# A change to a kernel

A Trainium2 kernel in raw Bass. Each change is traced through the code before it is run; then its result is given, and at the end why.

## The inputs

From the reference program:

~~~python
D_MODEL = 1024
BATCH = 1
SEQ = 1024
DEPTH = 1
CTX_LEN = 256
GRID_W = 64
N_MOD = 6
EPS = 1e-6
GLA_HEADS = 4
GLA_DK = 64
GLA_DV = 128
GLA_LR = 16
GLA_TAU = 16.0
GLA_CHUNK = 64
ML_HEADS = 4
ML_DH = 128
ML_CHUNK = 64
CONV_K = 3
N_GROUPS = 4
EXP_PER_GROUP = 8
N_EXPERTS = N_GROUPS * EXP_PER_GROUP
TOP_K = 2
D_EXPERT = 512
MOE_BLOCK = 128
GLA_QK_W = GLA_HEADS * GLA_DK
GLA_V_W = GLA_HEADS * GLA_DV
ML_W = ML_HEADS * ML_DH
MIX_W = GLA_V_W + ML_W
IN_SPLITS = (GLA_QK_W, GLA_QK_W, GLA_V_W, GLA_V_W, 2 * GLA_LR, 2 * ML_W, ML_W, ML_W, 2 * ML_HEADS, 2 * ML_HEADS)
IN_W = sum(IN_SPLITS)
MIX_WIDTH = 512
N_BRANCH = 4
MLA_HEADS = 8
QK_NOPE = 64
QK_ROPE = 32
V_HEAD = 64
Q_LORA = 384
KV_LORA = 256
ROPE_THETA = 10000.0
Q_BLOCK = 128
POOL_WINDOWS = (2, 4, 8, 16)
POOL_GROUP = MIX_WIDTH // 4
SSD_HEADS = 8
SSD_HEADDIM = 64
SSD_GROUPS = 2
SSD_STATE = 64
SSD_CHUNK = 128
CONV_WIDTH = 4
SSD_XBC = SSD_HEADS * SSD_HEADDIM + 2 * SSD_GROUPS * SSD_STATE
LRU_BLOCKS = 8
def setup_inputs(seed=0):
    out = dict(first_inputs(seed))
    for name, value in second_inputs(seed + 1).items():
        if name != "x":
            out[name + "_2"] = value
    return out
def setup_inputs(seed=0):
    import zlib
    import numpy as np
    out = dict(_drawn_inputs(seed))
    spreads = {}
    factors = {'ml_conv_b': 8.0,
     'ml_i_b': 8.0,
     'ml_norm_g': 3.014,
     'router_group_b': 3.49,
     'router_expert_b': 4.253,
     'q_norm_2': 8.0,
     'kv_norm_2': 8.0,
     'ssd_conv_b_2': 48.168,
     'ssd_d_2': 39.336,
     'lru_conv_b_2': 12.986,
     'lru_b_a_2': 200.0,
     'lru_b_i_2': 64.0,
     'g_ple_2': 200.0,
     'pool_scale_2': 5.961,
     'ssd_dt_bias_2': 64.0,
     'ssd_a_log_2': 8.0,
     'ssd_norm_2': 8.0,
     'lru_w_a_2': 2.925,
     'g_mlp_2': 3.628}
    for name, (base, spread) in spreads.items():
        noise = np.random.default_rng([zlib.crc32(name.encode()), seed]).standard_normal(out[name].shape)
        drawn = base * np.exp(spread * noise) if base else spread * noise
        out[name] = __import__('jax').numpy.asarray(drawn.astype(out[name].dtype))
    for name, factor in factors.items():
        out[name] = (out[name] * factor).astype(out[name].dtype)
    return out
~~~

## The kernel

This version passes the check below. Parts that the changes do not touch are left out, as marked.

~~~python
import math
from contextlib import ExitStack
import numpy as np
import concourse.bass as bass
from concourse import mybir
F32 = mybir.dt.float32
I32 = mybir.dt.int32
F32R = mybir.dt.float32r
U32 = mybir.dt.uint32
ALU = mybir.AluOpType
ACT = mybir.ActivationFunctionType
AX = mybir.AxisListType
P = 128
D = 1024
KD = D // P
SEQ, CTX = 1024, 256
TOT = CTX + SEQ
EPS = 1e-6
CH = 128
NCC, NCX = CTX // CH, SEQ // CH
NCH = NCC + NCX
GRID_W = 64
NEG = -1e30
BANK = 512
NE, NG, EG, DE = 32, 4, 8, 512
SLOT = 128
ALIGN = 256
NBLK = SEQ * 2 // SLOT + NE
class Stage:
    def __init__(self, nc, name, align=ALIGN):
        self.nc, self.name, self.stack, self.used, self.align = nc, name, ExitStack(), [], align
# ... lines 32 to 38 left out
    def sb(self, name, shape, dt=F32):
        return self.stack.enter_context(self.nc.sbuf_tensor(f"{self.name}_{name}", shape, dt, align_bytes=self.align if dt == F32R else 32))
    def ps(self, name, shape=(P, BANK)):
        return self.stack.enter_context(self.nc.psum_tensor(f"{self.name}_{name}", list(shape), F32))
    def sem(self, name):
        self.used.append(self.nc.alloc_semaphore(f"{self.name}_{name}"))
        return self.used[-1]
    def sems(self, name, n):
        return [self.sem(f"{name}{i}") for i in range(n)]
class Steps:
    def __init__(self, eng, sem, n=0):
        self.eng, self.sem, self.n = eng, sem, n
    def then(self, ins):
        ins.then_inc(self.sem, 1)
        self.n = self.n + 1
        self.eng.wait_ge(self.sem, self.n)
# ... lines 55 to 72 left out
        self.raw = [s.sb(f"raw{j}", [P, size]) for j in range(2)]
        self.high = [s.sb(f"high{j}", [P, size], F32R) for j in range(2)]
        self.low = [s.sb(f"low{j}", [P, size], F32R) for j in range(2)]
        self.one, self.filled = s.sb("one", [P, 1]), s.sem("filled")
        self.w_in, self.rounded, self.split, self.used = s.sems("w_in", 2), s.sem("rounded"), s.sems("split", 2), s.sems("used", 2)
# ... lines 78 to 102 left out
class Head:
    NT, SLABS, RING = 2 * KD, 4, 4
# ... lines 105 to 114 left out
        self.gain, self.shift = q.sb("gain", [P, 3, KD]), q.sb("shift", [P, 2, KD])
        self.pm, self.ps, self.slab = banks[0], banks[1:4], banks[4:8]
        self.x_in, self.w_in = s.sems("h_x_in", 3), s.sems("h_w_in", self.RING)
# ... lines 118 to 120 left out
        self.moved, self.turned = s.sem("h_moved"), s.sem("h_turned")
# ... lines 122 to 147 left out
        S = self.nc.scalar
# ... lines 149 to 216 left out
        V, st = self.nc.vector, Steps(dve, self.own)
        gain, shift, mod = self.gain, self.shift, self.mod
        def gather(i):
            a, m = self.ARRIVALS[i]
            for k in range(1, KD):
                dve.wait_ge(self.squared, i * KD + k + 1)
                if k > 1:
                    dve.wait_ge(self.gathered, i * (KD - 1) + k - 1)
                V.tensor_tensor(self.acc[:, a:a + m], self.acc[:, a:a + m], self.sq[k % 2][:, 0:m], ALU.add).then_inc(self.gathered, 1)
# ... lines 226 to 280 left out
class Inputs:
    def __init__(self, nc, s, A, R, hh, hl, banks):
        self.nc, self.A, self.R, self.h, self.banks = nc, A, R, (hh, hl), banks
# ... lines 284 to 286 left out
        self.raw, self.high, self.low = ([s.sb(f"{n}{j}", [P, D], dt) for j in range(2)] for n, dt in (("raw", F32), ("high", F32R), ("low", F32R)))
        self.one, self.ob = s.sb("one", [P, 1]), [s.sb(f"ob{j}", [P, BANK]) for j in range(3)]
        self.filled, self.begun, self.taken, self.rounded, self.turned, self.placed = (
            s.sem("z_" + n) for n in ("filled", "begun", "taken", "rounded", "turned", "placed"))
        self.w_in, self.split, self.used, self.stored = s.sems("w_in", 2), s.sems("split", 2), s.sems("used", 2), s.sems("z_stored", 3)
# ... lines 292 to 299 left out
        self.slot = {i: x % 3 for x, i in enumerate(sorted(self.rows + self.out))}
# ... lines 301 to 364 left out
    def rest(self, i):
        return self.A["ada_w"][Head.SLABS + i // 4][:, i % 4 * D:(i % 4 + 1) * D]
    def modulate(self, dve, count):
        for i in range(self.quarters, min(self.quarters + count, N_REST)):
            s = i // 4
            raw = self.spare_in(dve, "quarter", i)
# ... lines 371 to 398 left out
        S = self.nc.scalar
# ... lines 400 to 437 left out
class Embedding:
    UNITS = 2 * KD
    def __init__(self, nc, s, A, R, Z, hs, mem):
        self.nc, self.A, self.R, self.Z = nc, A, R, Z
        self.high, self.low = ([hs[:, x, k, 0:D] for k in range(4)] for x in range(2))
        self.rounded, self.split, self.made, self.taken = (s.sem("e_" + n) for n in ("rounded", "split", "made", "taken"))
# ... lines 444 to 450 left out
    def round(self, act):
        self.Z.arrived(act, len(self.Z.pieces) - 1)
        for i in range(4):
            raw = self.Z.spare_in(act, "part", i)
            self.nc.scalar.activation(self.high[i], raw[:], ACT.Copy).then_inc(self.rounded, 1)
    def halve(self, dve):
        for i in range(4):
            raw = self.Z.spare_in(dve, "part", i)
            dve.wait_ge(self.rounded, i + 1)
            self.nc.vector.tensor_tensor(self.low[i], raw[:], self.high[i].bitcast(F32), ALU.subtract).then_inc(self.split, 1)
    def multiply(self, pe, count):
        for m in range(self.multiplied, min(self.multiplied + count, self.UNITS)):
# ... lines 463 to 468 left out
            cut = slice(c * BANK, (c + 1) * BANK)
# ... lines 470 to 491 left out
class GridConv:
    TILES, QUERIES, ROWS = 8, 4, SEQ // GRID_W
    def __init__(self, nc, s, q, A, R, w, b):
        self.nc, self.A, self.R, self.w, self.b = nc, A, R, w, b
# ... lines 496 to 517 left out
        V, j, rows = self.nc.vector, n % 2, self.ROWS
        st = Steps(dve, self.own, self.steps)
# ... lines 520 to 535 left out
    def gate(self, act, n):
        act.wait_ge(self.summed, n + 1)
        cut = slice(0 if n >= self.QUERIES else CTX, TOT)
# ... lines 539 to 541 left out
class Linear:
# ... lines 543 to 547 left out
        self.nc, self.A, self.R, self.Z, self.pa, self.pk, self.pst, self.C = nc, A, R, Z, pa, pk, pst, C
# ... lines 549 to 579 left out
    def gates_vector(self, dve, C):
        V, st = self.nc.vector, Steps(dve, self.own)
# ... lines 582 to 586 left out
        for n in range(4):
# ... lines 588 to 605 left out
            first, rest = (slice(0, NCC), slice(NCC, NCH)) if d == 0 else (slice(NCC - 1, None, -1), slice(NCH - 1, NCC - 1, -1))
# ... lines 607 to 621 left out
        S, u = self.nc.scalar, self.u
# ... lines 623 to 627 left out
        S, g, u, f = self.nc.scalar, self.g, self.u, self.f
# ... lines 629 to 682 left out
        V = self.nc.vector
        st = Steps(dve, self.own, self.done + 3 * n)
# ... lines 685 to 726 left out
class Memory:
    W = ML_D + 1
    def __init__(self, nc, s, q, A, R, Z, banks, C, earlier):
        self.nc, self.A, self.R, self.Z, self.C, self.earlier = nc, A, R, Z, C, earlier
        self.X, self.Q, self.EQ, self.EX = banks[0:4:2], banks[1:4:2], banks[4], banks[5]
        self.banks = [banks[0], banks[1], banks[4]]
# ... lines 733 to 746 left out
        (self.zeroed, self.got, self.exped, self.rows, self.turned, self.own, self.read, self.k_in, self.queries_in, self.start, self.o_done, self.den_read, self.stepped, self.updated) = (
            s.sem("m_" + n) for n in ("zeroed", "got", "exped", "rows", "turned", "own", "read", "k_in", "queries_in", "start", "o_done", "den_read", "stepped", "updated"))
# ... lines 749 to 764 left out
        V, st = self.nc.vector, Steps(dve, self.own)
# ... lines 766 to 796 left out
        mend, before, kd = self.mend, self.mbefore, self.kd
# ... lines 798 to 808 left out
        S = self.nc.scalar
# ... lines 810 to 818 left out
        S = self.nc.scalar
# ... lines 820 to 850 left out
    def late(self, n, d):
# ... lines 852 to 913 left out
        S, i = self.nc.scalar, n - NCC
# ... lines 915 to 947 left out
    def vector(self, dve):
        V, H, W = self.nc.vector, ML_H, self.W
        heads = lambda x: x.rearrange("p (h t) -> p h t", h=H)
        three = lambda x: x[:, 0:3 * W].rearrange("p (h t) -> p h t", t=W)
        both = lambda x: x[:, 0:2 * W].rearrange("p (d t) -> p d t", t=W)
# ... lines 953 to 957 left out
        st = Steps(dve, self.own, self.steps)
# ... lines 959 to 963 left out
                V.tensor_tensor(self.arg[d][:], self.inter[d][i % 2][:], self.C["cut"][:, d].unsqueeze(1).broadcast_to([P, H, CH]), ALU.add).then_inc(self.masked[d], 1)
# ... lines 965 to 1022 left out
def first_scans(nc, A, R, mod, C):
    with Stage(nc, "zs", align=P) as s:
# ... lines 1025 to 1036 left out
        turned = [pst[:, 0], pst[:, 1]]
        lin_v = lin.v[:].rearrange("p c (h e) -> p c h e", h=GLA_H)
        with nc.Block() as block:
            @block.sync
            def _(sp):
# ... lines 1042 to 1069 left out
            def _(pool):
# ... lines 1071 to 1075 left out
            def _(pe):
# ... lines 1077 to 1104 left out
            def _(act):
# ... lines 1106 to 1147 left out
            def _(dve):
# ... lines 1149 to 1161 left out
class Bridge:
    H, NO, NW, NB, NT, NU = 8, 4, 3, 2, 3, 2 * KD
    def __init__(self, nc, A, R, C):
        self.nc, self.A, self.R, self.C, self.mod = nc, A, R, C, C["mod"]
    def overlay(self, t):
        self.out = [t.sb(f"out{j}", [P, 2, D]) for j in range(self.NO)]
# ... lines 1168 to 1179 stand in the diff
        self.topi, self.topf = s.sb("topi", [P, NCX, 8], U32), s.sb("topf", [P, NCX, 2])
# ... lines 1181 to 1190 stand in the diff
        self.wh, self.wl = ([s.sb(f"{n}{j}", [P, D], F32R) for j in range(self.NW)] for n in ("wh", "wl"))
        self.lt = s.sb("lt", [NG + NE, BANK])
        self.gm, self.gs, self.t8 = (s.sb(n, [P, NCX]) for n in ("gm", "gs", "t8"))
        self.x1 = [s.sb(f"x1{j}", [P, BANK]) for j in range(self.NT)]
        self.sqx, self.acc = s.sb("sqx", [P, BANK]), s.sb("acc", [P, BANK])
        self.w, self.rb = s.sb("w", [P, KD, NG + NE]), s.sb("rb", [P, NG + NE])
        self.gn, self.gain, self.rc, self.ss = s.sb("gn", [P, KD]), s.sb("gain", [P, 2, KD]), s.sb("rc", [P, NCX]), s.sb("ss", [P, NCX, self.H])
        self.ids, self.first, self.tokf = s.sb("ids", [P, NE]), s.sb("first", [P, NG]), s.sb("tokf", [P, NCX])
        self.bids, self.slot, self.sloti = s.sb("bids", [P, NBLK + 2]), s.sb("slot", [P, P]), s.sb("sloti", [P, P], I32)
        self.pt = [s.ps(f"pt{j}", [P, 2, BANK]) for j in range(2)]
        self.banks, self.lb, self.sm = [s.ps(f"b{j}") for j in range(self.NB)], s.ps("lb"), s.ps("sm")
        self.o_in, self.gate_in, self.w_in, self.x1_in, self.x1_out, self.row_out = (
            s.sems(n, k) for n, k in (("o_in", NCX), ("gate_in", 2), ("w_in", 2), ("x1_in", self.NT), ("x1_out", self.NT), ("row_out", 2)))
        (self.gn_in, self.g_in, self.added, self.squared, self.reduced, self.meant, self.rooted, self.inverted, self.normed, self.turned, self.silu,
         self.gained, self.gained_too, self.gated, self.rounded, self.left, self.w_high, self.split, self.used, self.x1_done, self.x1_sq, self.x1_gained,
         self.gathered, self.spread, self.shifted, self.biased, self.bias_read, self.logits, self.lt_done, self.summed, self.x_meant, self.x_rooted, self.x_inverted,
         self.l_turned, self.l_done, self.r_turned, self.r_moved, self.r_shifted, self.own, self.chosen, self.parted, self.soft, self.counted, self.noted, self.marked, self.listed,
         self.idx_out) = (s.sem(n) for n in (
# ... lines 1209 to 1217 left out
        A, R = self.A, self.R
# ... lines 1219 to 1281 left out
    def gpsimd(self, pool):
# ... lines 1283 to 1314 left out
        for b in range(2):
            pool.wait_ge(self.idx_out, b + 1)
            G.indirect_dma_start(out=self.rows_in[b][:], out_offset=None, in_=self.R["h2rows"],
                                 in_offset=bass.IndirectOffsetOnAxis(ap=self.idx[:, b:b + 1], axis=0)).then_inc(self.x_in[b], 16)
    def tensor(self, pe):
        T, C, mod = self.nc.tensor, self.C, self.mod
# ... lines 1321 to 1328 left out
        def unit(u):
# ... lines 1330 to 1336 left out
            cut, j = self.half(u // KD), u % self.NW
# ... lines 1338 to 1376 left out
        def count():
            pe.wait_ge(self.x1_done, self.NU - 1)
# ... lines 1379 to 1381 left out
            T.matmul(pos[:, 0:n], C["earlier"][:], flat(self.both), start=True, stop=False)
            T.matmul(pos[:, 0:n], C["ones"][:], flat(self.cum), start=False, stop=True).then_inc(self.counted, 1)
            pe.wait_ge(self.lt_done, 2)
            T.matmul(self.lb[:, 0:NE], C["ones"][:], self.cum[:, NCX - 1, :], start=True, stop=False)
            T.matmul(self.lb[:, 0:NE], C["ones"][:], self.both[:, NCX - 1, :], start=False, stop=True).then_inc(self.counted, 1)
        def listing(b):
            pe.wait_ge(self.marked, b + 1)
# ... lines 1389 to 1395 stand in the diff
        pe.wait_ge(self.g_in, 80)
        for k in range(KD):
            mm = T.matmul(self.banks[1][:, 0:E], mod[:, 3 * KD + k, 0:1].broadcast_to([P, P]), self.w[:, k, :], start=k == 0, stop=k == KD - 1)
        mm.then_inc(self.biased, 1)
# ... lines 1400 to 1423 left out
        rows(4)
        rows(5)
        rows(6)
        rows(7)
# ... lines 1428 to 1433 stand in the diff
            act.wait_ge(self.added, c + 1)
            S.activation(self.out[c % self.NO][:, 1], self.out[c % self.NO][:, 0], ACT.Square).then_inc(self.squared, 1)
        def gates(c, x):
            act.wait_ge(self.gate_in[x], 16 * (c + 1))
            S.activation(self.gate[:, 4 * x:4 * x + 4], self.gate[:, 4 * x:4 * x + 4], (ACT.Silu, ACT.Sigmoid)[x]).then_inc(self.silu, 1)
        def gains(c):
            act.wait_ge(self.gn_in, 16)
            act.wait_ge(self.silu, 2 * c + 2)
# ... lines 1442 to 1446 left out
        def round_(c):
            act.wait_ge(self.gated, c + 1)
            S.activation(self.mixh[:, :, c * CH:(c + 1) * CH], self.t[c % 2][:], ACT.Copy).then_inc(self.rounded, 1)
        def high(u):
            act.wait_ge(self.w_in[u % 2], 16 * (u // 2 + 1))
            if u >= self.NW:
                act.wait_ge(self.used, u - self.NW + 1)
            S.activation(self.wh[u % self.NW][:], self.wraw[u % 2][:], ACT.Copy).then_inc(self.w_high, 1)
# ... lines 1455 to 1539 left out
        for x in range(2):
            S.activation(self.shift[:, x * BANK:(x + 1) * BANK], self.pt[0][:, x], ACT.Copy).then_inc(self.shifted, 1)
# ... lines 1542 to 1556 left out
        taken(14)
        rows(3)
        taken(15)
        logits(1)
# ... lines 1561 to 1566 stand in the diff
        st = Steps(dve, self.own)
        heads = lambda x: x.rearrange("p (h e) -> p h e", h=H)
        def prologue():
            dve.wait_ge(self.g_in, 80)
            st.then(V.tensor_scalar(self.gain[:, 1, :], mod[:, 4 * KD:5 * KD, 0], 1.0, None, ALU.add))
            st.then(V.tensor_tensor(self.gain[:, 0, :], self.gain[:, 0, :], self.gain[:, 1, :], ALU.mult))
            st.then(V.tensor_scalar(self.first[:], self.ids[:, 0:NG], -1.0, float(NG), ALU.mult, ALU.add))
            dve.wait_ge(self.noted, 2)
            st.then(V.tensor_copy(self.tokf[:], self.tok[:, :, 0]))
            st.then(V.tensor_copy(self.slot[:], self.sloti[:]))
        def bias():
            dve.wait_ge(self.biased, 1)
            V.tensor_tensor(self.rb[:], self.banks[1][:, 0:NG + NE], self.rb[:], ALU.add).then_inc(self.bias_read, 1)
# ... lines 1580 to 1588 left out
        def norm(c):
# ... lines 1590 to 1592 left out
            V.tensor_tensor(heads(self.out[c % self.NO][:, 1]), heads(self.out[c % self.NO][:, 0]), self.ss[:, c].unsqueeze(2).broadcast_to([P, H, CH]), ALU.mult).then_inc(self.normed, 1)
        def gate(c):
# ... lines 1595 to 1597 left out
            if c >= 2:
                dve.wait_ge(self.left, c - 1)
            V.tensor_tensor(self.t[c % 2][:], self.pt[c % 2][:].rearrange("p b (n t) -> p (b n) t", t=CH), self.gate[:, :, c % 4 * CH:(c % 4 + 1) * CH], ALU.mult).then_inc(self.gated, 1)
        def low(c):
            at = slice(c * CH, (c + 1) * CH)
            dve.wait_ge(self.rounded, c + 1)
# ... lines 1604 to 1609 left out
        def gather(u):
            dve.wait_ge(self.x1_sq, u + 1)
            n = self.sums_up_to(u)
            if n > 1:
                dve.wait_ge(self.gathered, n - 1)
            V.tensor_tensor(self.acc[:], self.acc[:], self.sqx[:], ALU.add).then_inc(self.gathered, 1)
# ... lines 1616 to 1628 left out
        def choose(c):
            s = slice(4 * c, 4 * c + 4)
            gl, el = self.L[:, s, 0:NG], self.L[:, s, NG:NG + NE]
            oh, key, em, gm = self.oh[:, s], self.key[:, s], self.em[:, s], self.gm[:, s]
# ... lines 1633 to 1640 left out
            V.tensor_tensor(groups(em), groups(el), every(oh), ALU.mult).then_inc(self.own, 1)
# ... lines 1642 to 1655 left out
        def cumulate(c):
# ... lines 1657 to 1663 left out
            V.tensor_tensor(self.cum[:, last], self.cum[:, last - 1], self.both[:, last - 1], ALU.add).then_inc(self.chosen, 1)
        def soften(c):
            s = slice(4 * c, 4 * c + 4)
            V.tensor_tensor(self.e5[:, s, NG], self.top[:, s, 1], self.top[:, s, 0], ALU.subtract).then_inc(self.parted, 1)
            V.tensor_tensor(self.e5[:, s, 0:NG], self.L[:, s, 0:NG], self.gm[:, s].unsqueeze(2).broadcast_to([P, 4, NG]), ALU.subtract).then_inc(self.parted, 1)
        def weigh(c):
            s, wt = slice(4 * c, 4 * c + 4), self.C["wt"]
            dve.wait_ge(self.soft, c + 1)
            st.then(V.tensor_reduce(self.gs[:, s], self.e5[:, s, 0:NG], AX.X, ALU.add))
            st.then(V.tensor_scalar(self.t8[:, s], self.e5[:, s, NG], 1.0, None, ALU.add))
            st.then(V.tensor_tensor(self.gs[:, s], self.gs[:, s], self.t8[:, s], ALU.mult))
            st.then(V.reciprocal(wt[:, s, 0], self.gs[:, s]))
            st.then(V.tensor_tensor(wt[:, s, 1], wt[:, s, 0], self.e5[:, s, NG], ALU.mult))
        def mark():
# ... lines 1678 to 1691 stand in the diff
            nb, ends = self.nb, self.ends
            dve.wait_ge(self.counted, 2)
            V.memset(self.one[:], 1.0).then_inc(self.own, 1)
            st.n += 1
            st.then(V.tensor_scalar(nb[:], self.lb[:, 0:NE], 1.0 / SLOT, 0.5 - 0.5 / SLOT, ALU.mult, ALU.add))
# ... lines 1697 to 1700 left out
            st.then(V.scalar_tensor_tensor(self.base[:], self.before[:].unsqueeze(1).broadcast_to([P, NCX, NE]), float(SLOT), pos, ALU.mult, ALU.add))
# ... lines 1702 to 1706 left out
        def blocks():
            ends, bids, evens = self.ends, self.bids, self.evens
            st.then(V.scalar_tensor_tensor(evens[:], bids[:], 2.0, ends[:, NE - 1:NE].broadcast_to([P, NBLK + 2]), ALU.mult, ALU.is_lt))
            st.then(V.tensor_reduce(self.before[:, 0:1], evens[:], AX.X, ALU.add))
            st.then(V.tensor_copy(self.pairs[:], self.before[:, 0:1]))
            st.then(V.tensor_tensor(self.le[:], bids[:].unsqueeze(2).broadcast_to([P, NBLK + 2, NE]),
                                    ends[:].unsqueeze(1).broadcast_to([P, NBLK + 2, NE]), ALU.is_ge))
            st.then(V.tensor_reduce(bids[:], self.le[:], AX.X, ALU.add))
            st.then(V.tensor_scalar(bids[:], bids[:], float(NE - 1), None, ALU.min))
            st.then(V.tensor_copy(self.owner[:], bids[:]))
# ... lines 1717 to 1768 left out
        dve.wait_ge(self.left, NCX)
# ... lines 1770 to 1789 left out
        gather(13)
        x1(15)
        gather(14)
        gather(15)
        mean(1)
        logits(1)
        choose(1)
        cumulate(1)
        mark()
# ... lines 1799 to 1816 stand in the diff
        x = B.rows_in
# ... lines 1818 to 1825 stand in the diff
            def count(eng):
                return eng.value_load(pairs[0:1, 0:1], min_val=NE // 2, max_val=NBLK // 2)
            @block.sync
            def _(sp):
                def unit(m, slot, e, part):
                    if not isinstance(m, int) or m >= 3:
                        sp.wait_ge(left, m * 2 - 4)
                    sp.dma_start(raw[slot][:], A["expert_w"][e * 3 + part]).then_inc(raw_in[slot], 16)
# ... lines 1834 to 1837 left out
                with sp.Fori(0, n) as i:
                    for j in range(2):
                        b = i * 2 + j
                        after = sp.value_load(owner[0:1, bass.ds(b + 1, 1)], min_val=0, max_val=NE - 1)
                        later = sp.value_load(owner[0:1, bass.ds(b + 2, 1)], min_val=0, max_val=NE - 1)
                        unit(b * 3 + 4, 1, after, 1)
                        unit(b * 3 + 5, 2, later, 0)
                        unit(b * 3 + 6, 0, after, 2)
# ... lines 1846 to 1854 stand in the diff
                for c in range(NCX):
# ... lines 1856 to 1865 stand in the diff
                        pool.wait_ge(x_in[j], i * 16 + 16)
                        gather(b + 2, j)
                for j in range(2):
                    pool.wait_ge(x_in[j], n * 16 + 16)
            @block.tensor
            def _(pe):
                def rows_turned(b, i, j):
                    pe.wait_ge(x_in[j], i * 16 + 16)
# ... lines 1874 to 1876 left out
                def up(u, out, start, j, halves=(0, 1)):
                    for x_ in halves:
                        pe.wait_ge(left, start + x_ + 1)
                        for k in range(4 * x_, 4 * x_ + 4):
                            cut = slice(k * DE, (k + 1) * DE)
                            mm = product3(nc, out[:], (xh[j][:, k, :], xl[j][:, k, :]), (wh[u][:, cut], wl[u][:, cut]), k == 0, k == KD - 1)
                        mm.then_inc(used, 1)
                def hid_turned(b):
                    pe.wait_ge(hid_done, b + 1)
                    for k in range(DE // P):
                        mm = nc.tensor.transpose(pt[:, k * P:(k + 1) * P], hid[:, k * P:(k + 1) * P], C["ident"][:])
                    mm.then_inc(h_turned, 1)
                rows_turned(0, 0, 0)
                pe.wait_ge(xl_done, 1)
                up("g", pg, 0, 0)
                n = count(pe)
                with pe.Fori(0, n) as i:
                    for j in range(2):
                        b = i * 2 + j
                        pe.wait_ge(xl_done, b + 1)
                        rows_turned(b + 1, i + j, 1 - j)
                        up("u", pu, b * 6 + 2, j)
                        pe.wait_ge(xl_done, b + 2)
                        pe.wait_ge(silu, b + 1)
# ... lines 1901 to 1903 left out
                        pe.wait_ge(hl_done, b + 1)
                        pe.wait_ge(taken, b)
                        for x_ in range(2):
                            pe.wait_ge(left, b * 6 + (7 + x_))
                            for k in range(2 * x_, 2 * x_ + 2):
                                for g in range(2):
                                    cut = slice(k * D + g * BANK, k * D + (g + 1) * BANK)
                                    mm = product3(nc, py[:, g * BANK:(g + 1) * BANK], (hh[:, k, :], hl[:, k, :]),
                                                  (wh["o"][:, cut], wl["o"][:, cut]), k == 0, k == DE // P - 1)
                            mm.then_inc(used, 1)
            @block.scalar
            def _(act):
                S = nc.scalar
                def high(u, slot, loads, x_):
                    act.wait_ge(raw_in[slot], loads * 16 + 16)
                    S.activation(half(wh[u], x_), half(raw[slot], x_), ACT.Copy).then_inc(rounded, 1)
                def rows_high(b, j):
                    act.wait_ge(turned, b + 1)
                    S.activation(xh[j][:], turn(px[:]), ACT.Copy).then_inc(xh_done, 1)
# ... lines 1923 to 1933 stand in the diff
                    for x_ in range(2):
                        high(u, m % 3, m // 3, x_)
                act.wait_ge(C["cleared"], 32)
                n = count(act)
                with act.Fori(0, n) as i:
                    for j in range(2):
                        b = i * 2 + j
                        rows_high(b + 1, 1 - j)
                        for x_ in range(2):
                            act.wait_ge(used, b * 6 + (3 + x_))
                            high("u", 1, b + 1, x_)
                        act.wait_ge(h_turned, b + 1)
                        S.activation(hh[:], turn(pt[:]), ACT.Copy).then_inc(hh_done, 1)
                        for x_ in range(2):
                            act.wait_ge(used, b * 6 + (5 + x_))
# ... lines 1949 to 1958 left out
                        act.dma_start(R["yrows"][bass.ds(b * SLOT, SLOT), :], y[j][:]).then_inc(stored[j], 16)
# ... lines 1960 to 1963 left out
            def _(dve):
                V = nc.vector
                def low(u, slot, order, x_):
                    dve.wait_ge(rounded, order + 1)
                    V.tensor_tensor(half(wl[u], x_), half(raw[slot], x_), half(wh[u], x_).bitcast(F32), ALU.subtract).then_inc(left, 1)
                def rows_rest(b, j):
                    dve.wait_ge(xh_done, b + 1)
# ... lines 1971 to 1992 left out
def first_block(nc, A, R, C):
    with Stage(nc, "b1") as s:
# ... lines 1995 to 1997 left out
        with Stage(nc, "moe") as m:
            B = Bridge(nc, A, R, C)
# ... lines 2000 to 2003 left out
            with Stage(nc, "br") as s:
                B.room(s)
                with nc.Block() as block:
                    @block.sync
                    def _(sp):
                        B.load(sp)
                    @block.gpsimd
                    def _(pool):
                        B.gpsimd(pool)
                    @block.tensor
                    def _(pe):
                        B.tensor(pe)
                    @block.scalar
                    def _(act):
                        B.scalar(act)
                    @block.vector
                    def _(dve):
# ... lines 2021 to 2035 left out
class Join:
    NR = 4
    def __init__(self, nc, s, q, A, R, C, high, rest, gains, banks):
        self.nc, self.A, self.R, self.C, self.h, self.gains = nc, A, R, C, (high, rest), gains
# ... lines 2040 to 2048 left out
        self.got, self.x_in = s.sems("j_got", self.NR), s.sems("j_x_in", 4)
# ... lines 2050 to 2061 left out
    def residual(self, sp, q):
        cut = slice(q * 2 * P, (q + 1) * 2 * P)
# ... lines 2064 to 2076 left out
    def gather(self, pool, t):
        if t >= self.NR:
            pool.wait_ge(self.mixed, t - self.NR + 1)
        for k in range(2):
            self.nc.gpsimd.indirect_dma_start(out=self.r[t % self.NR][k][:], out_offset=None, in_=self.R["yrows"],
                                              in_offset=bass.IndirectOffsetOnAxis(ap=self.dest[:, t, k:k + 1], axis=0)).then_inc(self.got[t % self.NR], 16)
    def cut(self, c):
# ... lines 2084 to 2099 left out
        V, st = self.nc.vector, Steps(dve, self.own)
# ... lines 2101 to 2171 left out
        S = self.nc.scalar
# ... lines 2173 to 2208 left out
    def tensor(self, pe, unit):
        T, C = self.nc.tensor, self.C
# ... lines 2211 to 2262 left out
class Projection:
    def __init__(self, nc, s, A, R, h, banks):
        self.nc, self.R, self.h, self.total, self.banks = nc, R, h, 2 * N_UG, banks
        self.W = Weights(nc, s, A["w_ug"], D, N_UG)
        self.ob = [s.sb(f"ob{j}", [P, SEQ]) for j in range(2)]
        self.begun, self.taken, self.stored = s.sem("begun"), s.sem("u_taken"), s.sems("u_stored", 2)
# ... lines 2269 to 2286 left out
    def unit(self, pe, *ms, part=None):
# ... lines 2288 to 2292 left out
        for k in range(KD) if part is None else range(part * KD // 2, (part + 1) * KD // 2):
            for m in ms:
                n, c = divmod(m, 2)
                cut = slice(c * BANK, (c + 1) * BANK)
# ... lines 2297 to 2330 left out
class Rope:
# ... lines 2332 to 2335 left out
    def room(self, q):
# ... lines 2337 to 2342 left out
        V, st, cosf, sinf = self.nc.vector, Steps(dve, self.own), self.cos, self.sin
# ... lines 2344 to 2367 left out
        self.nc, self.A, self.R, self.F, self.ps = nc, A, R, F, banks
        self.room, self.g = ([q.sb(f"{n}{j}", [P, w]) for j in range(4)] for n, w in (("x", PAD + SEQ), ("g", SEQ)))
# ... lines 2370 to 2376 left out
        self.x_in, self.g_in = s.sem("l_x_in"), s.sem("l_g_in")
# ... lines 2378 to 2391 left out
        V, st = self.nc.vector, Steps(dve, self.own)
# ... lines 2393 to 2435 left out
        S, a, t, sp8 = self.nc.scalar, self.a, self.t, self.sp8
# ... lines 2437 to 2469 left out
        self.nc, self.A, self.R, self.F, self.ps, self.buf = nc, A, R, F, banks, buf
# ... lines 2471 to 2486 left out
        V, st, pad = self.nc.vector, Steps(dve, self.own), PAD
# ... lines 2488 to 2525 left out
        self.nc, self.A, self.R, self.F, self.ps, self.C, self.earlier = nc, A, R, F, banks, C, earlier
# ... lines 2527 to 2536 left out
            self.xb, self.S, self.t = [f.sb(f"xb{j}", [P, SH * SHD]) for j in range(2)], f.sb("S", [P, SH * SHD]), f.sb("t", [P, SH * SHD])
# ... lines 2538 to 2564 left out
        V, C = self.nc.vector, self.C
        st = Steps(dve, self.own)
# ... lines 2567 to 2593 left out
            V.tensor_tensor(self.L[i % 2][:], self.L[i % 2][:], C["cut"][:, 0:1, :].broadcast_to([P, SH, P]), ALU.min).then_inc(self.lready, 1)
# ... lines 2595 to 2702 left out
        S, ps = self.nc.scalar, self.ps
# ... lines 2704 to 2755 left out
class Attention:
# ... lines 2757 to 2759 left out
        self.nc, self.A, self.R, self.F, self.ps, self.C, self.rope, self.earlier = nc, A, R, F, banks, C, rope, earlier
# ... lines 2761 to 2938 left out
    def vector(self, dve):
# ... lines 2940 to 2961 left out
        def query(h):
            for c in range(2):
                cut = slice(c * BANK, (c + 1) * BANK)
# ... lines 2965 to 2989 left out
        for n in range(MH * self.QB):
# ... lines 2991 to 2996 left out
            sm = self.sm[n % 2]
# ... lines 2998 to 3011 left out
def mixers(nc, A, R, C, h, gains):
    with Stage(nc, "m") as s:
# ... lines 3014 to 3026 left out
        with nc.Block() as block:
            @block.sync
            def _(sp):
# ... lines 3030 to 3052 left out
            def _(pool_):
# ... lines 3054 to 3058 left out
            def _(pe):
# ... lines 3060 to 3066 left out
            def _(act):
# ... lines 3068 to 3075 left out
            def _(dve):
# ... lines 3077 to 3080 left out
                ssd.vector(dve)
                att.vector(dve)
                dve.wait_ge(F.taken, 2 * N_UG)
# ... lines 3084 to 3094 stand in the diff
        total = 4 * KD
        with nc.Block() as block:
            def y_of(b):
                return R["y"][4 * b:4 * b + 4].rearrange("k p t -> p k t")
            @block.sync
            def _(sp):
                sp.dma_start(yr[:], y_of(BRANCHES[0])).then_inc(y_in, 16)
                for n in range(total):
                    if n % 2 == 0:
# ... lines 3104 to 3106 left out
                        sp.dma_start(W.raw[i % 2][:], W.w[i]).then_inc(W.w_in[i % 2], 16)
# ... lines 3108 to 3114 left out
            def _(pool):
                W.halve(pool)
            @block.tensor
            def _(pe):
                for n in range(total):
# ... lines 3120 to 3123 left out
                    for c in range(2):
                        cut = slice(c * BANK, (c + 1) * BANK)
# ... lines 3126 to 3134 left out
            def _(act):
# ... lines 3136 to 3152 left out
            def _(dve):
# ... lines 3154 to 3185 left out
def second_block(nc, A, R, C, out):
    tiles_of = lambda r: r.rearrange("k p t -> p k t")
    with Stage(nc, "b2") as s:
        gains = s.sb("gains", [P, 4, KD])
        high, rest = s.sb("high", [P, KD, SEQ], F32R), s.sb("rest", [P, KD, SEQ], F32R)
# ... lines 3191 to 3193 left out
class Tail:
    NB, PAIRS, FIRST = 7, 16, 16
# ... lines 3196 to 3523 left out
        def high(f):
            if f < self.NF:
                g, x = self.order[f]
                if f >= self.FIRST and x in self.s_buf:
                    act.wait_ge(self.summed, self.sum_at[g, x])
                else:
                    act.wait_ge(self.ff1_in[g % 2], 32 * (g // 2 + 1))
            else:
                v = f - self.NF
                if self.PASSES[v // 16][1]:
                    act.wait_ge(self.wsummed, self.wsum_at[v])
                else:
                    act.wait_ge(self.ff2_in[v % 4], self.loads[v])
            S.activation(self.wh[:, f % 4], self.source(f), ACT.Copy).then_inc(self.rounded, 1)
# ... lines 3538 to 3649 left out
    def vector(self, dve):
        V = self.nc.vector
        def gather(j, n):
            dve.wait_ge(self.squared, KD * j + n + 1)
            if n >= 2:
                dve.wait_ge(self.gathered, (KD - 1) * j + n - 1)
            V.tensor_tensor(self.acc[j][:], self.acc[j][:], self.sq[j][n % 2][:], ALU.add).then_inc(self.gathered, 1)
# ... lines 3657 to 3908 left out
def tail(nc, A, R, C, out, high, rest, gains):
    with Stage(nc, "t") as s:
        T = Tail(nc, s, A, R, C, out, high, rest, gains)
        with nc.Block() as block:
            @block.sync
            def _(sp):
                T.load(sp)
            @block.gpsimd
            def _(pool):
                T.low(pool)
            @block.tensor
            def _(pe):
                T.tensor(pe)
            @block.scalar
            def _(act):
                T.scalar(act)
            @block.vector
            def _(dve):
# ... lines 3927 to 3931 left out
def program(nc, A, out):
    R = {k: nc.dram_tensor(k, shape, F32, kind="Internal").ap() for k, shape in SCRATCH.items()}
    R["slots"] = nc.dram_tensor("slots", ((NBLK + 2) * SLOT, 16), I32, kind="Internal").ap()
    with Stage(nc, "all") as s:
# ... lines 3936 to 3941 left out
        with nc.Block() as block:
            @block.vector
            def _(dve):
# ... lines 3945 to 4060 left out
~~~

## The check

Each version is built for the chip and then run in the instruction-level simulator with its race detector on. The run must end, and the outputs must be finite and agree with the reference within bounds. A version can fail by a data race, a semaphore race, a deadlock, NaN or inf, wrong values, a read of memory that it has not written, or a refusal by the build. The simulator fills memory that was never written with NaN and refuses most reads of bytes that still belong to an earlier tile.

## Change 1, to the kernel above

~~~diff
--- before.py
+++ after.py
@@ -1168,12 +1168,16 @@
         self.gate = t.sb("gate", [P, KD, BANK])
         self.t = [t.sb(f"t{j}", [P, KD, CH]) for j in range(2)]
     def small(self, m):
-        self.idx, self.tok = m.sb("idx", [P, 2], I32), m.sb("tok", [P, NCX, 16], I32)
+        self.idx, self.tok = m.sb("idx", [P, 3], I32), m.sb("tok", [P, NCX, 16], I32)
         self.owner, self.pairs = m.sb("owner", [P, NBLK + 2], I32), m.sb("pairs", [P, 1], I32)
     def keep(self, m):
         self.raw = [m.sb(f"raw{j}", [P, 4 * D]) for j in range(2)]
         self.rows_in = [m.sb(f"rows_in{j}", [P, D]) for j in range(2)]
-        self.raw_in, self.x_in = m.sems("raw_in", 3), m.sems("x_in", 2)
+        self.mixh, self.mixl = m.sb("mixh", [P, KD, SEQ], F32R), m.sb("mixl", [P, KD, SEQ], F32R)
+        self.raw_in, self.x_in, self.e_rounded = m.sems("raw_in", 3), m.sems("x_in", 2), m.sem("e_rounded")
+    def expert_halves(self):
+        high, low = (t[:].rearrange("p k t -> p (k t)") for t in (self.mixh, self.mixl))
+        return ({u: t[:, x * 4 * D:(x + 1) * 4 * D] for x, u in enumerate("gu")} for t in (high, low))
     def room(self, s):
         self.row = [s.sb(f"row{j}", [P, D]) for j in range(2)]
         self.L, self.em, self.top = s.sb("L", [P, NCX, NG + NE]), s.sb("em", [P, NCX, NE]), s.sb("top", [P, NCX, 8])
@@ -1181,10 +1185,9 @@
         self.hot, self.both, self.cum = s.sb("hot", [P, NCX, 2, NE]), s.sb("both", [P, NCX, NE]), s.sb("cum", [P, NCX, NE])
         self.shift = s.sb("shift", [P, D])
         self.oh, self.key, self.e5 = s.sb("oh", [P, NCX, NG]), s.sb("key", [P, NCX, NG]), s.sb("e5", [P, NCX, NG + 1])
-        self.mixh, self.mixl = s.sb("mixh", [P, KD, SEQ], F32R), s.sb("mixl", [P, KD, SEQ], F32R)
         self.x1g = s.sb("x1g", [P, KD, SEQ])
         with Stage(self.nc, s.name + "l") as t:
-            self.le, self.evens, self.marks = t.sb("le", [P, NBLK + 2, NE]), t.sb("evens", [P, NBLK + 2]), t.sb("marks", [P, NCX, P])
+            self.le, self.evens, self.marks = t.sb("le", [P, NBLK + 2, NE]), t.sb("evens", [P, NBLK + 2]), [t.sb(f"marks{j}", [P, NCX, P]) for j in range(2)]
             self.nb, self.ends, self.before, self.one = (t.sb(n, [P, NE]) for n in ("nb", "ends", "before", "one"))
             self.base, self.destf, self.late, self.one_in = t.sb("base", [P, NCX, NE]), t.sb("destf", [P, NCX, 2]), t.sb("late", [P, NCX, 2]), t.sb("one_in", [P, NCX])
         self.wraw = [s.sb(f"wraw{j}", [P, D]) for j in range(2)]
@@ -1389,7 +1392,7 @@
             pe.wait_ge(self.x1_done, self.NU)
             pe.wait_ge(self.l_done, NCX)
             for c in range(NCX):
-                mm = T.matmul((self.banks[1], self.sm)[b][:, 0:1], self.marks[:, c, :], self.tokf[:, c:c + 1], start=c == 0, stop=c == NCX - 1)
+                mm = T.matmul((self.banks[1], self.sm, self.lb)[b][:, 0:1], self.marks[b // 2][:, c, :], self.tokf[:, c:c + 1], start=c == 0, stop=c == NCX - 1)
             mm.then_inc(self.listed, 1)
         for c in range(4):
             turn(c)
@@ -1428,6 +1431,7 @@
         count()
         listing(0)
         listing(1)
+        listing(2)
     def scalar(self, act):
         S = self.nc.scalar
         def square(c):
@@ -1561,6 +1565,13 @@
         root_x(1)
         for ch in range(4, NCX):
             rows(ch)
+        act.wait_ge(self.used, self.NU)
+        high, _ = self.expert_halves()
+        for j, u in enumerate("gu"):
+            act.wait_ge(self.raw_in[j], 16)
+            for x in range(2):
+                cut = slice(x * 2 * D, (x + 1) * 2 * D)
+                S.activation(high[u][:, cut], self.raw[j][:, cut], ACT.Copy).then_inc(self.e_rounded, 1)
         soft(1)
     def vector(self, dve):
         V, mod, H = self.nc.vector, self.mod, self.H
@@ -1678,14 +1689,14 @@
             dve.wait_ge(self.counted, 1)
             pos = self.banks[0][:, 0:NCX * NE].rearrange("p (c e) -> p c e", e=NE)
             st.then(V.scalar_tensor_tensor(self.one_in[:], pos[:, :, 0], 1.0, self.both[:, :, 0], ALU.add, ALU.mult))
-            spot()
-        def mark_next():
-            st.then(V.tensor_scalar(self.late[:], self.destf[:], 1.0 - SLOT, 0.0, ALU.add, ALU.max))
-            st.then(V.scalar_tensor_tensor(self.late[:], self.destf[:], 2.0 * SLOT, self.late[:], ALU.is_lt, ALU.mult))
+            spot(0)
+        def mark_next(b):
+            st.then(V.tensor_scalar(self.late[:], self.destf[:], 1.0 - b * SLOT, 0.0, ALU.add, ALU.max))
+            st.then(V.scalar_tensor_tensor(self.late[:], self.destf[:], (b + 1.0) * SLOT, self.late[:], ALU.is_lt, ALU.mult))
             st.then(V.tensor_reduce(self.one_in[:], self.late[:], AX.X, ALU.add))
-            spot()
-        def spot():
-            V.tensor_tensor(self.marks[:], self.slot[:].unsqueeze(1).broadcast_to([P, NCX, P]), self.one_in[:].unsqueeze(2).broadcast_to([P, NCX, P]), ALU.is_equal).then_inc(self.marked, 1)
+            spot(b)
+        def spot(b):
+            V.tensor_tensor(self.marks[b // 2][:], self.slot[:].unsqueeze(1).broadcast_to([P, NCX, P]), self.one_in[:].unsqueeze(2).broadcast_to([P, NCX, P]), ALU.is_equal).then_inc(self.marked, 1)
         def place():
             n = NCX * NE
             pos = self.banks[0][:, 0:n].rearrange("p (c e) -> p c e", e=NE)
@@ -1799,18 +1810,22 @@
         place()
         dve.wait_ge(self.listed, 1)
         V.tensor_copy(self.idx[:, 0:1], self.banks[1][:, 0:1]).then_inc(self.idx_out, 1)
-        mark_next()
+        mark_next(1)
         soften(1)
+        mark_next(2)
+        blocks()
         dve.wait_ge(self.listed, 2)
         V.tensor_copy(self.idx[:, 1:2], self.sm[:, 0:1]).then_inc(self.idx_out, 1)
-        blocks()
         weigh(1)
+        dve.wait_ge(self.listed, 3)
+        V.tensor_copy(self.idx[:, 2:3], self.lb[:, 0:1]).then_inc(self.idx_out, 1)
 def experts(nc, A, R, C, B):
     U = 4 * D
     with Stage(nc, "ex") as s:
         owner, pairs, raw_in, x_in = B.owner, B.pairs, B.raw_in, B.x_in
         raw = [*B.raw, s.sb("raw2", [P, U])]
-        wh, wl = ({u: s.sb(f"{n}{u}", [P, U], F32R) for u in "guo"} for n in ("wh", "wl"))
+        wh, wl = B.expert_halves()
+        wh["o"], wl["o"] = s.sb("who", [P, U], F32R), s.sb("wlo", [P, U], F32R)
         xh, xl = ([s.sb(f"{n}{j}", [P, KD, P], F32R) for j in range(2)] for n in ("xh", "xl"))
         hid, hh, hl = s.sb("hid", [P, DE]), s.sb("hh", [P, DE // P, P], F32R), s.sb("hl", [P, DE // P, P], F32R)
         idx, y = ([s.sb(f"{n}{j}", shape, dt) for j in range(2)] for n, shape, dt in (("idx", [P, 16], I32), ("y", [P, D], F32)))
@@ -1818,8 +1833,9 @@
         px, py, pg, pu, pt = s.ps("px", [P, 2 * BANK]), s.ps("py", [P, 2 * BANK]), s.ps("pg"), s.ps("pu"), s.ps("pt")
         carry = s.sb("carry", [P, 1])
         idx_in, scattered, stored = s.sem("idx_in"), s.sem("scattered"), s.sems("stored", 2)
-        (carried, rounded, left, used, turned, xh_done, xl_done, silu, hid_done, h_turned, hh_done, hl_done, taken) = (s.sem(n) for n in (
-            "carried", "rounded", "left", "used", "turned", "xh_done", "xl_done", "silu", "hid_done", "h_turned", "hh_done", "hl_done", "taken"))
+        rounded = B.e_rounded
+        (carried, left, used, turned, xh_done, xl_done, silu, hid_done, h_turned, hh_done, hl_done, taken) = (s.sem(n) for n in (
+            "carried", "left", "used", "turned", "xh_done", "xl_done", "silu", "hid_done", "h_turned", "hh_done", "hl_done", "taken"))
         turn = lambda t: t.rearrange("p (k t) -> p k t", t=P)
         half = lambda t, x: t[:, x * 2 * D:(x + 1) * 2 * D]
         with nc.Block() as block:
@@ -1846,9 +1862,9 @@
             @block.gpsimd
             def _(pool):
                 def gather(b, j):
-                    pool.wait_ge(carried, b - 1)
+                    pool.wait_ge(carried, b - 2)
                     pool.dma_start(idx[j][:], R["slots"][bass.ds(b * SLOT, SLOT), :]).then_inc(idx_in, 16)
-                    pool.wait_ge(idx_in, (b - 1) * 16)
+                    pool.wait_ge(idx_in, (b - 2) * 16)
                     nc.gpsimd.tensor_tensor(carry[:], C["ones"][:, 0:1], C["ones"][:, 0:1], ALU.add).then_inc(carried, 1)
                     nc.gpsimd.indirect_dma_start(out=x[j][:], out_offset=None, in_=R["h2rows"],
                                                  in_offset=bass.IndirectOffsetOnAxis(ap=idx[j][:, 0:1], axis=0)).then_inc(x_in[j], 16)
@@ -1856,10 +1872,18 @@
                     for k in range(2):
                         nc.gpsimd.indirect_dma_start(out=R["slots"], out_offset=bass.IndirectOffsetOnAxis(ap=C["dest"][:, c, k:k + 1], axis=0),
                                                      in_=B.tok[:, c, :], in_offset=None).then_inc(scattered, 16)
+                    if c == 0:
+                        pool.wait_ge(turned, 1)
+                        pool.wait_ge(x_in[0], 16)
+                        nc.gpsimd.indirect_dma_start(out=x[0][:], out_offset=None, in_=R["h2rows"],
+                                                     in_offset=bass.IndirectOffsetOnAxis(ap=B.idx[:, 2:3], axis=0)).then_inc(x_in[0], 16)
                 pool.wait_ge(scattered, 16 * 2 * NCX)
                 nc.gpsimd.tensor_tensor(carry[:], C["ones"][:, 0:1], C["ones"][:, 0:1], ALU.add).then_inc(carried, 1)
+                pool.wait_ge(turned, 2)
+                pool.wait_ge(x_in[1], 16)
+                gather(3, 1)
                 n = count(pool)
-                with pool.Fori(0, n) as i:
+                with pool.Fori(1, n) as i:
                     for j in range(2):
                         b = i * 2 + j
                         pool.wait_ge(turned, b + 1)
@@ -1923,11 +1947,7 @@
                 def gate(b):
                     act.wait_ge(hid_done, b)
                     S.activation(hid[:], pg[:], ACT.Silu).then_inc(silu, 1)
-                for x_ in range(2):
-                    high("g", 0, 0, x_)
                 rows_high(0, 0)
-                for x_ in range(2):
-                    high("u", 1, 0, x_)
                 act.wait_ge(used, 2)
                 S.activation(hid[:], pg[:], ACT.Silu).then_inc(silu, 1)
                 for m, u in ((2, "g"), (3, "o")):
@@ -3084,11 +3104,11 @@
 def merge(nc, A, R, high, rest):
     with Stage(nc, "me") as s:
         turns = 4 * KD // 2
+        yh, yl = [high[:, 4:8], s.sb("yh", [P, 4, SEQ], F32R)], [rest[:, 4:8], s.sb("yl", [P, 4, SEQ], F32R)]
         W = Weights(nc, s, A["w_branch"], D, turns)
         acc, t = s.sb("acc", [P, KD, SEQ]), s.sb("t", [P, SEQ])
         g = [s.sb(f"g{j}", [P, SEQ]) for j in range(4)]
         yr = s.sb("yr", [P, 4, SEQ])
-        yh, yl = [high[:, 4:8], s.sb("yh", [P, 4, SEQ], F32R)], [rest[:, 4:8], s.sb("yl", [P, 4, SEQ], F32R)]
         ps = [s.ps(f"p{j}", [P, 2 * BANK]) for j in range(4)]
         y_in, y_high, y_low, g_in, gated, summed, weighed, added, rounded, left = (
             s.sem("y_in"), s.sem("y_high"), s.sem("y_low"), s.sems("g_in", 4), *(s.sem(n) for n in ("gated", "summed", "weighed", "added", "acc_rounded", "left")))
~~~

### Trace

1. Hunks, in order.
- `small`: `idx` grows to three columns.
- `keep`: `mixh`, `mixl` (each [P, 8, 1024] F32R) move here from `room`, behind `raw` and `rows_in`. Semaphore `e_rounded` is new. `expert_halves` views them as "g" and "u".
- `room`: the two tiles go; `marks` becomes two buffers.
- `listing` takes bank `lb` for b=2; PE calls `listing(2)`.
- Bridge `scalar`: four ACT copies into `mixh` before `soft(1)`.
- `mark_next(b)`, `spot(b)`, a third index copy, `blocks()` earlier.
- `experts`: wh/wl g and u are views; `rounded` is `B.e_rounded`; the gather of block 2 is issued early; the pool loop starts at 1; ACT's first copies go.
- `merge`: `yh`, `yl` are allocated before `W`.

2. Do the expert views fit? A row of `mixh` is 8·1024 = 8192 elements; "g" takes 0:4096 and "u" 4096:8192. ACT writes them after `act.wait_ge(self.used, self.NU)`, NU=16, once PE has finished with the tile. DVE's `low`, which read `mixh`, precedes those matmuls through `left`. No conflict on this use. Where the prefetches into `raw[0]`, `raw[1]` are issued is left out.

3. Is the `rounded` count kept? ACT raises `e_rounded` four times: g0, g1, u0, u1. The removed block raised it four times in the same order, and `dve.wait_ge(rounded, order + 1)` reads the same numbers. The removed `raw_in` waits reappear in the bridge. The semaphore belongs to stage `m`, which encloses both users. Counts agree.

4. Third listing. `spot(2)` writes `marks[1]`, which no earlier matmul reads. `spot(1)` writes `marks[0]` after `listed` 1. `mark_next(2)` rewrites `one_in` without waiting on `marked`; the earlier reader `spot(1)` is on the same VectorE, a strict FIFO by the Trainium skill's PSUM page, and later completions (`st.then`) are awaited before the write. The write into `lb` by PE waits `marked` 3, which follows the read of `lb` into `nb` on DVE. No other group is open there. The values: destf 256 gives late 1, destf 383 gives 128, as for block 1 with its own bounds.

5. Stage "l" aliases `wraw` and `wh`. It grows from about 12.4 to 16.5 KB and touches `wh0` and `wh1`. Its first write, `one_in`, follows `counted` 1. PE completes matmuls in program order, so the units issued before `count()` are done; the exact place of `count()` is printed after the rows work, last but for the listings. This closes.

6. Pool in `experts`. Gather 2 waits `turned` 1 and `x_in[0]` 16 and raises it to 32. `gather(3, 1)` waits `carried` 1 and `idx_in` 16. Trip i=1, j=0: `gather(4, 0)` waits `carried` 2, `idx_in` 32, `x_in[0]` 32. Last: each `x_in` has n+1 gathers, matching `n * 16 + 16`. `turned` 2 comes from the `j=0` half of PE's first trip, which needs no gather that `experts` issues. No cycle.

7. Now the moved tiles: what else shares their bytes? `overlay(t)` makes `out` (4 × 8192 = 32768 B), `gate` (16384 B) and `t` (2 × 4096 B), 57344 B together, in a stage of its own. Its call is left out, but the printed space bounds where it can be. Old `keep` is 40960 B. Old `room`: row to e5 19552, mix tiles 65536, x1g 32768, wraw 8192, wh and wl 24576, lt 2048, x1 6144, sqx and acc 4096, the rest near 3000, about 166000. Together that is 207 thousand B of about 208 KiB, before constants. So `overlay` cannot lie beside them; it must share bytes.

8. Which bytes? `room` is printed through its allocations and does not call `overlay`. Placed after `keep` and before `room`, the old overlay would cover row..e5 (19552 B) and then 37 KB of old `mixh` and `mixl`, live at the same time as `t`: impossible for a passing version. Placed before `keep`, it covers `raw` (32768), `rows_in` (8192) and 16384 B of row..shift, all late buffers, and stops short of old `mixh`. Only this fits, and it explains why `small` and `keep` are separate. Neither `overlay` nor the part with its call is in the diff.

9. With the new `keep`, offsets from its start are: raw 0–32768, rows_in 32768–40960, `mixh` 40960 on. The overlay: out 0–32768, gate 32768–49152, t[0] 49152–53248, t[1] 53248–57344. Hence gate's upper 8192 B are `mixh` k=0,1; t[0] is `mixh` k=2; t[1] is `mixh` k=3 (alignment shifts this by little).

10. Run c=0. `round_(0)` on ACT: `S.activation(self.mixh[:, :, c * CH:(c + 1) * CH], self.t[c % 2][:], ACT.Copy)` writes k=2 columns 0:128, the first 512 B of t[0], its own source, and k=3 columns 0:128, the first 512 B of t[1]. DVE's `gate(1)` writes all of t[1]; the `left` wait exists only for `c >= 2`, and nothing printed waits for `rounded` 1. Two engines write the same bytes with no order. c=2: `gate(2)` waits `left` 1 and rewrites t[0], destroying k=2 of chunk 0. At c=4 the second load of `gate` by DMA writes over k=0,1 of every chunk while PE has still to read it. Values would be wrong as well as unordered.

11. Correction to step 2: its closure holds only for the expert use; the earlier life of `mixh` is not private any more.

12. `merge` only reorders allocations; `yh` and `yl` depend on nothing from `W`. Nothing follows.

13. Weighing. Semaphore counts, listing and pool chain hold. The overlap of `mixh` with `gate` and `t` is the fault, inferred from sizes since the call line is unseen. Its first form is unordered ACT and DVE writes of t[1]/`mixh` k=3, which a race detector should meet before outputs are compared; wrong values rank second. The forecast is a data race.

Verdict before the run: it fails with a data race (chance of passing: 17 in 100).

### Result

The version failed with a data race.

~~~text
RaceCondition: Single-core race (core 0)
READ(mn_gate) without proper synchronization with prior op WRITE(moe_mixh) which is Activation instruction #568, but this READ is only synchronized with Activation instructions through #566.
Prior Instruction I-6742 : ACT Activation wait:S[br_gated]>=1 out=[dt.float32r@moe_mixh_set:[[8192, 128], [1024, 8], [1, 128]]] in=[dt.float32@mn_t0_set:[[1024, 128], [1, 1024]], 0, 1, 0] func=ActivationFunctionType.Copy  update:S[br_rounded]++1
Current Instruction I-7009 : DVE TensorTensor wait:S[br_gained_too]>=4 out=[dt.float32@mn_t1_set:[[1024, 128], [1, 1024]]] in=[dt.float32@br_pt1_set:[[1024, 128], [1, 1024]], dt.float32@mn_gate_set+128:[[4096, 128], [512, 8], [1, 128]]] op=AluOpType.mult  update:S[br_gated]++1
Prior Instruction Traceback:
  File 
~~~

## Trying a fix

Steps 9 and 10 found it: `gate(1)`, reading `mn_gate` at +128, is ordered after ACT only through #566, while `round_(0)` writes `moe_mixh` in #568. A repair must put 16384 more bytes of late buffers between `rows_in` and `mixh`, as before the change.

~~~diff
--- before.py
+++ after.py
@@ -1174,4 +1174,9 @@
         self.raw = [m.sb(f"raw{j}", [P, 4 * D]) for j in range(2)]
         self.rows_in = [m.sb(f"rows_in{j}", [P, D]) for j in range(2)]
+        self.row = [m.sb(f"row{j}", [P, D]) for j in range(2)]
+        self.L, self.em, self.top = m.sb("L", [P, NCX, NG + NE]), m.sb("em", [P, NCX, NE]), m.sb("top", [P, NCX, 8])
+        self.topi, self.topf = m.sb("topi", [P, NCX, 8], U32), m.sb("topf", [P, NCX, 2])
+        self.hot, self.both, self.cum = m.sb("hot", [P, NCX, 2, NE]), m.sb("both", [P, NCX, NE]), m.sb("cum", [P, NCX, NE])
+        self.shift = m.sb("shift", [P, D])
         self.mixh, self.mixl = m.sb("mixh", [P, KD, SEQ], F32R), m.sb("mixl", [P, KD, SEQ], F32R)
         self.raw_in, self.x_in, self.e_rounded = m.sems("raw_in", 3), m.sems("x_in", 2), m.sem("e_rounded")
@@ -1180,9 +1185,4 @@
         return ({u: t[:, x * 4 * D:(x + 1) * 4 * D] for x, u in enumerate("gu")} for t in (high, low))
     def room(self, s):
-        self.row = [s.sb(f"row{j}", [P, D]) for j in range(2)]
-        self.L, self.em, self.top = s.sb("L", [P, NCX, NG + NE]), s.sb("em", [P, NCX, NE]), s.sb("top", [P, NCX, 8])
-        self.topi, self.topf = s.sb("topi", [P, NCX, 8], U32), s.sb("topf", [P, NCX, 2])
-        self.hot, self.both, self.cum = s.sb("hot", [P, NCX, 2, NE]), s.sb("both", [P, NCX, NE]), s.sb("cum", [P, NCX, NE])
-        self.shift = s.sb("shift", [P, D])
         self.oh, self.key, self.e5 = s.sb("oh", [P, NCX, NG]), s.sb("key", [P, NCX, NG]), s.sb("e5", [P, NCX, NG + 1])
         self.x1g = s.sb("x1g", [P, KD, SEQ])
~~~

`row` through `shift` take 19136 B, so `mixh` starts at least 60096 B into `keep`, past the overlay's 57344 B, and those buffers return to their old offsets. They now stay allocated in `experts`: 125632 B of `keep` plus 80032 B is 205664 B, below the bridge's roughly 207104 B, which already fits beside the constants. Alignment should cost little. The remaining risk is a second fault, hidden so far, in the early expert halves, third listing or pool chain. Chance of passing: 80 in 100.

The patched version passed the check.

The pass confirms that the longer `keep` frees `mixh` of the overlay; whether each moved buffer has its old offset was not checked, and nothing was run on a chip. The patch cures the fault and keeps the whole change. It gives up 19136 bytes in `experts`. The cause's "must put 16384 more bytes" is too strong: "between `rows_in` and `mixh`" is one placement, and 57344 - 40960 is its least size. The overlay's place rests on a left-out call.

## Why change 1 failed

Two engines on shared bytes, at least one of them writing, need a wait between them: the architecture page of the Trainium skill calls unsynchronised access to the same memory a real hazard. Before the change 16384 bytes of late buffers stood between `rows_in` and the overlay's end. A chip would be harmed: the engines are independent, and by the code later gate products in `t[0]` overwrite `mixh` k=2 (not run).

The trace in hindsight. The forecast was right. Steps 7 to 10 decided it, from sizes and an inferred place for the unseen `overlay` call; the names in the message bear that inference out.

Step 10 picked the right two instructions, but through the write of `t[1]` against k=3; the message reports the read of `gate`, whose sharing step 9 had listed. At exact offsets `round_(0)` would hit columns 0:128 of `gate` rows 4 and 6, beside the columns that `gate(1)` reads, so a small alignment shift of `mixh` is the likely source of the reported overlap.

One clause of step 10 is false: "nothing printed waits for `rounded` 1". The printed `low(c)` has `dve.wait_ge(self.rounded, c + 1)`. That wait would order `gate(1)` only if `low(0)` came first; the calls are left out, and the race shows that it did not.

The patched version leaves the listing, pool and `e_rounded` code as it is, which supports steps 3 to 6 for the simulator only. It has neither the `t[0]` overwrite nor the later `gate` load over `mixh`.

To carry over. When a tile moves to an outer allocation stage, add up in bytes every overlay that shares that stage's start, and check that the tile begins beyond the longest one or that, on the bytes they share, waits put all uses of the one before the first write of the other.
